# A change to a kernel

A Trainium2 kernel in Tile for eight cores. Each change is traced through the code before it is run; then its result is given, and at the end why.

## The inputs

From the reference program:

~~~python
D_MODEL = 1024
BATCH = 1
SEQ = 1024
DEPTH = 1
GRID_W = 64
CTX_LEN = 256
D_MIX = D_MODEL
D_CONV = D_MIX // 2
CONV_HEADS = 8
CONV_HEAD_DIM = D_CONV // CONV_HEADS
D_CONV_H = (CONV_HEADS // 2) * CONV_HEAD_DIM
D_SSM = D_MIX - D_CONV
SSM_GROUP = 16
SSM_GROUPS = D_SSM // SSM_GROUP
SSM_STATE = 64
D_IN = 3 * D_CONV + D_SSM
D_FF = 2816
N_MOD = 9
EPS = 1e-6
DT_MIN = 1e-3
DT_MAX = 1e-1
kernel_name = "hymba_style_conv_s5_macaron_dit_block"
_drawn_inputs = setup_float32
def setup_float32(seed: int = 0) -> dict:
    key = jax.random.key(0)
    ks = iter(jax.random.split(key, 40))
    f32 = jnp.float32
    def nrm(shape, scale):
        return scale * jax.random.normal(next(ks), shape, f32)
    def gain(shape):
        return 1.0 + nrm(shape, 0.05)
    L = DEPTH
    G, P, H = SSM_GROUPS, SSM_STATE, SSM_GROUP
    return {
        'x': nrm((BATCH, SEQ, D_MODEL), 1.0),
        'c': nrm((BATCH, D_MODEL), 1.0),
        'ctx': nrm((BATCH, CTX_LEN, D_MODEL), 1.0),
        'c_ctx': nrm((D_MODEL,), 1.0),
        'w_ada': nrm((L, D_MODEL, N_MOD * D_MODEL), 0.5 * D_MODEL ** -0.5),
        'b_ada': nrm((L, N_MOD * D_MODEL), 0.02),
        'ffn1_g_pre': gain((L, D_MODEL)),
        'ffn1_g_post': gain((L, D_MODEL)),
        'ffn1_w_gu': nrm((L, D_MODEL, 2 * D_FF), D_MODEL ** -0.5),
        'ffn1_w_down': nrm((L, D_FF, D_MODEL), D_FF ** -0.5),
        'mix_g_pre': gain((L, D_MODEL)),
        'mix_g_post': gain((L, D_MODEL)),
        'w_in': nrm((L, D_MODEL, D_IN), D_MODEL ** -0.5),
        'conv_w': nrm((L, 3, D_CONV), 3 ** -0.5),
        'ssm_lam_re': -0.5 + nrm((L, 2, G, P), 0.01),
        'ssm_lam_im': math.pi * jnp.arange(P, dtype=f32) + nrm((L, 2, G, P), 0.01),
        'ssm_log_dt': jax.random.uniform(next(ks), (L, 2, G), f32, math.log(DT_MIN), math.log(DT_MAX)),
        'ssm_b_re': nrm((L, 2, G, P, H), H ** -0.5),
        'ssm_b_im': nrm((L, 2, G, P, H), H ** -0.5),
        'ssm_c_re': nrm((L, 2, G, H, P), 0.5),
        'ssm_c_im': nrm((L, 2, G, H, P), 0.5),
        'ssm_d': nrm((L, D_SSM), 0.5),
        'w_glu': nrm((L, D_SSM, D_SSM), D_SSM ** -0.5),
        'b_glu': nrm((L, D_SSM), 0.02),
        'w_out': nrm((L, D_MIX, D_MODEL), D_MIX ** -0.5),
        'ffn2_g_pre': gain((L, D_MODEL)),
        'ffn2_g_post': gain((L, D_MODEL)),
        'ffn2_w_gu': nrm((L, D_MODEL, 2 * D_FF), D_MODEL ** -0.5),
        'ffn2_w_down': nrm((L, D_FF, D_MODEL), D_FF ** -0.5),
    }
def setup_float32(seed=0):
    import zlib
    import numpy as np
    out = dict(_drawn_inputs(seed))
    spreads = {}
    factors = {'ctx': 173.64,
     'c_ctx': 41.032,
     'ffn1_g_pre': 4.784,
     'ffn1_g_post': 6.721,
     'mix_g_post': 3.53,
     'ssm_lam_re': 200.0,
     'b_glu': 55.137,
     'ffn2_g_pre': 5.712,
     'ffn2_g_post': 7.574,
     'w_glu': 2.683,
     'ssm_lam_im': 3.648,
     'ssm_log_dt': 4.189,
     'ssm_b_re': 4.015,
     'ssm_b_im': 3.853,
     'ssm_c_re': 4.018,
     'ssm_c_im': 4.025}
    for name, (base, spread) in spreads.items():
        noise = np.random.default_rng([zlib.crc32(name.encode()), seed]).standard_normal(out[name].shape)
        drawn = base * np.exp(spread * noise) if base else spread * noise
        out[name] = jnp.asarray(drawn.astype(out[name].dtype))
    for name, factor in factors.items():
        out[name] = (out[name] * factor).astype(out[name].dtype)
    return out
def setup_inputs():
    return {k: jnp.asarray(v).astype(jnp.bfloat16) for k, v in setup_float32(0).items()}
~~~

## The kernel

This version passes the check below. Parts that the changes do not touch are left out, as marked.

~~~python
import math
import concourse.bass as bass
from concourse import mybir
from concourse.libnrt import CoreAddress, get_dma_mask_from_physical, logical_to_physical_core_id
from concourse.replica_groups import get_hbm_peer
BF = mybir.dt.bfloat16
F32 = mybir.dt.float32
I32 = mybir.dt.int32
AF = mybir.ActivationFunctionType
ALU = mybir.AluOpType
POOL = mybir.EngineType.Pool
P = 128
GROUPS = [list(range(8))]
EPS = 1e-6
MAGIC = 12582912.0
TWO_PI = 2.0 * math.pi
SIN_SCALE = TWO_PI * (1.0 - 3e-7)
NX, NC = 128, 32
NT = NX + NC
FG = [(0, 2), (2, 5), (5, 8), (8, 11)]
def input_shard_spec():
    c8 = ("core_a", "core_b", "hbm")
# ... lines 23 to 37 left out
class Kernel:
    def __init__(self, tc, ins, outs, pool, psum):
        self.tc, self.nc, self.ins, self.out = tc, tc.nc, ins, outs[0]
        self.pool, self.psum = pool, psum
        self.flip = 0
    def sb(self, shape, dtype, name, tag=None, bufs=1):
        if tag is None:
            return self.pool.tile(shape, dtype, name=name)
        return self.pool.tile(shape, dtype, name=name, tag=tag, bufs=bufs)
    def ps(self, shape, dtype, tag):
        return self.psum.tile(shape, dtype, name="ps_" + tag, tag=tag)
    def exchange(self, out, src, kind, pattern):
        with self.tc.collective(replica_groups=GROUPS, shared_outs=[out], sems=1) as cc:
            inc = cc.remote_dma_broadcast_einops(out, src, remote_sem=cc.sems[0], **{kind: pattern})
            cc.wait_inc(cc.sems[0], inc, acquire=[out])
    def to_peer(self, pairs, stream):
        tc = self.tc
        with tc.collective(replica_groups=GROUPS, shared_outs=[o for o, _ in pairs], sems=len(pairs), stream=stream) as cc:
            for arm in tc.SwitchCoreId([POOL], n=128):
                peer = get_hbm_peer(arm.pa)
                for (o, src), sem in zip(pairs, cc.sems):
                    cc.remote_dma(o, src, remote_sem=sem, pid=peer.peer_pid, routing_id=peer.peer_routing_id, dma_engine_mask=peer.peer_dma_mask)
            for (o, _), sem in zip(pairs, cc.sems):
                cc.wait_inc(sem, 16, acquire=[o])
    def rsqrt(self, v, shape, name, out=None):
        nc = self.nc
        y = self.sb(shape, F32, name + "_y")[:]
        t = self.sb(shape, F32, name + "_t")[:]
        nc.vector.tensor_scalar(out=y.bitcast(I32), in0=v.bitcast(I32), scalar1=1, scalar2=None, op0=ALU.arith_shift_right)
        nc.vector.tensor_scalar(out=y.bitcast(I32), in0=y.bitcast(I32), scalar1=-1.0, scalar2=float(0x5F3759DF), op0=ALU.mult, op1=ALU.add)
        for _ in range(2):
            nc.vector.scalar_tensor_tensor(out=t, in0=y, scalar=-0.5, in1=y, op0=ALU.mult, op1=ALU.mult)
            nc.vector.tensor_tensor(out=t, in0=t, in1=v, op=ALU.mult)
            nc.vector.scalar_tensor_tensor(out=y, in0=t, scalar=1.5, in1=y, op0=ALU.add, op1=ALU.mult)
        return y
    def evac(self, out, in_):
        self.flip ^= 1
        if self.flip:
            self.nc.scalar.copy(out=out, in_=in_)
        else:
            self.nc.vector.tensor_copy(out=out, in_=in_)
    def rms_scale(self, out, sums):
        t = self.sb([P, NT], F32, "rms", "rms", 2)[:, 0 : out.shape[-1]]
        self.nc.scalar.activation(out=t, in_=sums, func=AF.Sqrt, scale=1.0 / 1024.0, bias=self.eps[:])
        with self.nc.allow_low_precision(reason="the scale multiplies bf16 activations"):
            self.nc.vector.reciprocal(out=out, in_=t)
    def preload(self, func, after):
        t = self.sb([1, 1], F32, "preload", "preload", 2)
        self.nc.scalar.activation(out=t[:], in_=after, func=func, scale=0.0, bias=self.eps[0:1, :])
    def hold(self, tile_elem, after, engine=None):
        if after is not None:
            (engine or self.nc.gpsimd).tensor_copy(out=tile_elem, in_=after)
    def load_gu(self, name, h, i, after=None, engine=None):
        src = self.ins[name][0].rearrange("(k p) c -> p k c", p=P)
        a, b = FG[i]
        w = self.sb([P, 8, 2, 128 * (b - a)], BF, name + str(i), "gu%d" % i)
        self.hold(w[0:1, 0, 0, 0:1], after, engine)
        for j in range(2):
            self.nc.sync.dma_start(out=w[:, :, j, :], in_=src[:, :, bass.ds(h * 1408 + (j * 2816 + a * 128), 128 * (b - a))])
        return w
    def load_down(self, name, after=None):
        src = self.ins[name][0].rearrange("(f p) c -> p f c", p=P)
        tiles = []
        for i, (a, b) in enumerate(((0, 6), (6, 11))):
            w = self.sb([P, b - a, 1024], BF, name + str(i), "wd%d" % i)
            if i == 0:
                self.hold(w[0:1, 0, 0:1], after)
            self.nc.sync.dma_start(out=w[:], in_=src[:, a:b, :])
            tiles.append(w)
        return tiles
    def gate_up(self, rhs, n, wgu, then=None):
        nc = self.nc
        act = self.sb([P, 11, 2 * NT], BF, "ffn_act", "ffn_act")
        def mm(p, i, f, gu, k, j):
            cs = slice((f - FG[i][0]) * 128, (f - FG[i][0]) * 128 + 128)
            nc.tensor.matmul(p[:], lhsT=wgu[i][:, k, gu, cs], rhs=rhs(k, j), start=k == 0, stop=k == 7)
        def finish(pg, pu, f, cols):
            m = cols.stop - cols.start
            sg = self.sb([P, 2 * NT], BF, "ffn_sg", "ffn_sg", 2)
            nc.scalar.activation(out=sg[:, 0:m], in_=pg[:], func=AF.Silu)
            nc.vector.tensor_tensor(out=act[:, f, cols], in0=sg[:, 0:m], in1=pu[:], op=ALU.mult)
        work = [(0, None, 0)] + [(0, f, 1) for f in range(*FG[0])] + [(i, f, None) for i in (1, 2, 3) for f in range(*FG[i])]
        for step, (i, f, j) in enumerate(work):
            if f is None:
                fs = range(*FG[0])
# ... lines 123 to 138 left out
        self.preload(AF.Sqrt, act[0:1, 10, 0:1])
        return act
    def down_t(self, act, cols, wd, j):
        py = self.ps([P, 2, cols.stop - cols.start], F32, "y")
        for i in range(2):
            d = 2 * j + i
            for f in range(11):
                w = wd[0][:, f] if f < 6 else wd[1][:, f - 6]
                self.nc.tensor.matmul(py[:, i, :], lhsT=w[:, d * 128 : (d + 1) * 128], rhs=act[:, f, cols], start=f == 0, stop=f == 10)
        return py
    def down(self, act, cols, wd, half, plus=None):
        py = self.ps([P, 512], F32, "y")
        for f in range(11):
            w = wd[0][:, f] if f < 6 else wd[1][:, f - 6]
            self.nc.tensor.matmul(py[:], lhsT=act[:, f, cols], rhs=w[:, half * 512 : half * 512 + 512], start=f == 0, stop=f == 10 and not plus)
        if plus:
            self.nc.tensor.matmul(py[:], lhsT=plus[0][:], rhs=plus[1], start=False, stop=True)
        return py
    def add_normed(self, y, gp, x, name):
        nc, sb = self.nc, self.sb
        V = nc.vector
        ss = sb([P, 4], F32, name + "_ss")
        r = sb([P, 2], F32, name + "_r")
        z = sb([P, 2, 512], BF, name + "_z", "r_z")
        o = sb([P, 2, 512], BF, name + "_o", name + "_o")
        ys = [y(0), y(1)]
        for i in range(2):
            sqj = sb([P, 512], BF, name + "_sq", "A", 4)
            nc.scalar.activation(out=sqj[:], in_=ys[1 - i], func=AF.Square, accum_out=ss[:, 1 - i : 2 - i])
            V.tensor_tensor(out=z[:, i], in0=ys[i], in1=gp[:, 512 * i : 512 * i + 512], op=ALU.mult)
        V.tensor_tensor(out=ss[:, 0:1], in0=ss[:, 0:1], in1=ss[:, 1:2], op=ALU.add)
        self.rms_scale(r[:, 0:1], ss[:, 0:1])
        for i in range(2):
            V.scalar_tensor_tensor(out=o[:, i], in0=z[:, i], scalar=r[:, 0:1], in1=x[:, 512 * i : 512 * i + 512], op0=ALU.mult, op1=ALU.add)
            sqj = sb([P, 512], BF, name + "_sq", "A", 4)
            nc.scalar.activation(out=sqj[:], in_=o[:, i], func=AF.Square, accum_out=ss[:, 2 + i : 3 + i])
        V.tensor_tensor(out=ss[:, 2:3], in0=ss[:, 2:3], in1=ss[:, 3:4], op=ALU.add)
        self.rms_scale(r[:, 1:2], ss[:, 2:3])
        return o, r[:, 1:2]
    def spread(self, col, name, tag):
        bc = self.sb([P, 8, P], BF, name, tag)
        self.nc.gpsimd.tensor_copy(out=bc[:], in_=col.unsqueeze(2).to_broadcast([P, 8, P]))
        return bc
    def row_of(self, bc, ident, name):
        nc = self.nc
        o = self.sb([P, 1024], BF, name)
        for half in range(2):
            ps = self.ps([P, 4, P], F32, "u")
            for k in range(4):
                nc.tensor.matmul(ps[:, k, :], lhsT=bc[:, 4 * half + k, :], rhs=ident, start=True, stop=True)
            nc.scalar.copy(out=o[:, 512 * half : 512 * half + 512], in_=ps[:].rearrange("p k d -> p (k d)"))
        return o
    def keep_warm(self, rhs, n):
        p = self.ps([P, rhs.shape[-1]], F32, "g")
        for i in range(n):
            self.nc.tensor.matmul(p[:], lhsT=self.ones[:], rhs=rhs, start=True, stop=True)
    def build(self):
        tc, nc, ins, sb = self.tc, self.nc, self.ins, self.sb
        V = nc.vector
        pid = nc.sync.partition_id()
        hf = pid & 1
        gpid = nc.gpsimd.partition_id()
        ident = sb([P, P], BF, "ident")
        nc.gpsimd.memset(ident[:], 0.0)
        nc.gpsimd.affine_select(out=ident[:], in_=ident[:], pattern=[[-1, P]], base=0, channel_multiplier=1, compare_op=ALU.not_equal, fill=1.0)
        st2 = sb([64, P], BF, "st2")
        V.memset(st2[:], 0.0)
        self.ones = sb([P, P], BF, "ones")
        V.memset(self.ones[:], 1.0)
        self.eps = sb([P, 1], F32, "eps")
        V.memset(self.eps[:], EPS)
        warm = sb([P, 1], F32, "warm")
        nc.scalar.activation(out=warm[:], in_=self.ones[:, 0:1], func=AF.Silu)
        vec = sb([96, P], BF, "vec")
        dtr = sb([4, 2], BF, "dtr")
        wada = sb([P, 9216], BF, "wada", "wada")[:].rearrange("p (g k c) -> p g k c", k=8, g=3)
        wa = ins["w_ada"][0].rearrange("(k p) c -> p k c", p=P)
        a, q = nc.scalar, nc.gpsimd
        a.dma_start(out=st2[0:8, :], in_=ins["c"][0, :].rearrange("(k p) -> k p", p=P))
        a.dma_start(out=st2[8:16, :], in_=ins["c_ctx"][:].rearrange("(k p) -> k p", p=P))
        a.dma_start(out=dtr[:], in_=ins["ssm_log_dt"][0].rearrange("d g -> g d"))
        a.dma_start(out=vec[88:92, :], in_=ins["ssm_lam_re"][0].rearrange("d g p -> g d p"))
        a.dma_start(out=vec[92:96, :], in_=ins["ssm_lam_im"][0].rearrange("d g p -> g d p"))
        xo, xp = sb([P, 1024], BF, "xo", "xo"), sb([P, 1024], BF, "xp", "own")
        cc = sb([64, 1024], BF, "cc", "y")
        nc.sync.dma_start(out=xo[:], in_=ins["x"][0, bass.ds(hf * 128, 128), :])
        nc.sync.dma_start(out=xp[:], in_=ins["x"][0, bass.ds(hf * -128 + 128, 128), :])
        nc.sync.dma_start(out=cc[0:32, :], in_=ins["ctx"][0, bass.ds(hf * 32, 32), :])
        nc.sync.dma_start(out=cc[32:64, :], in_=ins["ctx"][0, bass.ds(hf * -32 + 32, 32), :])
        q.dma_start(out=vec[0:72, :], in_=ins["b_ada"][0, :].rearrange("(k p) -> k p", p=P))
        gains = ["ffn1_g_pre", "ffn1_g_post", "mix_g_pre", "mix_g_post", "ffn2_g_pre", "ffn2_g_post"]
        for i, nm in enumerate(gains[:2]):
            q.dma_start(out=vec[72 + 8 * i : 80 + 8 * i, :], in_=ins[nm][0, :].rearrange("(k p) -> k p", p=P))
        nc.sync.dma_start(out=wada[:, 0], in_=wa[:, :, bass.ds(pid * 384, 384)])
# ... lines 233 to 239 left out
        nc.sync.dma_start(out=st2[24:28, :], in_=ins["ssm_d"][0, :].rearrange("(g h) -> g h", h=16).unsqueeze(1).to_broadcast([4, 8, 16]))
        for i, nm in enumerate(gains[2:]):
            nc.sync.dma_start(out=st2[28 + 8 * i : 36 + 8 * i, :], in_=ins[nm][0, :].rearrange("(k p) -> k p", p=P))
        braw = [sb([P, 4, 16], BF, "braw%d" % i) for i in range(2)]
        craw = [sb([64, 2, 64], BF, "craw%d" % i) for i in range(2)]
        def load_rest():
            wgu1.extend(self.load_gu("ffn1_w_gu", hf, i) for i in (2, 3))
            for i, r in enumerate(("re", "im")):
                for d in range(2):
                    nc.sync.dma_start(out=braw[i][64 * d : 64 * d + 64, :, :], in_=ins["ssm_b_" + r][0, d].rearrange("g p h -> p g h"))
                nc.sync.dma_start(out=craw[i][:], in_=ins["ssm_c_" + r][0].rearrange("d g h p -> (g h) d p"))
            for g in (1, 2):
                nc.sync.dma_start(out=wada[:, g], in_=wa[:, :, bass.ds(pid * 384 + g * 3072, 384)])
            return self.load_down("ffn1_w_down")
        def ada_matmuls(g):
            pa = self.ps([P, 3, 2], F32, "m")
            for i in range(3):
                for k in range(8):
                    nc.tensor.matmul(pa[:, i, :], lhsT=wada[:, g, k, i * 128 : (i + 1) * 128], rhs=cs[:, k, :], start=k == 0, stop=k == 7)
            return pa
        def ada_send(g, pa):
            ma = sb([P, 6], F32, "ma%d" % g)
            V.tensor_copy(out=ma[:], in_=pa[:].rearrange("p i w -> p (i w)"))
            mr = sb([P, 8, 6], F32, "mr%d" % g)
            self.exchange(mr[:], ma[:], "repeat", "R p f -> S p R f")
            return mr
        def ada(g):
            return ada_send(g, ada_matmuls(g))
        def finish_ada(g, mr):
            md[g] = sb([P, 24, 2], F32, "md%d" % g)
            V.tensor_tensor(out=md[g][:], in0=mr[:].rearrange("p r (i w) -> p (r i) w", w=2), in1=vT[:, g * 24 : g * 24 + 24].unsqueeze(2).to_broadcast([P, 24, 2]), op=ALU.add)
        def pre_mods(g, w):
            gs = sb([P, 8], F32, "gs%d%d" % (g, w))
            V.scalar_tensor_tensor(out=gs[:], in0=md[g][:, 8:16, w], scalar=1.0, in1=gcols[2 * g], op0=ALU.add, op1=ALU.mult)
            sh = sb([P, 8], F32, "sh%d%d" % (g, w))
            V.tensor_copy(out=sh[:], in_=md[g][:, 0:8, w])
            return gs, sh
        def post_mods(g, w, scale):
            gp = sb([P, 8], F32, "gp%d%d" % (g, w))
            V.scalar_tensor_tensor(out=gp[:], in0=md[g][:, 16:24, w], scalar=scale, in1=gcols[2 * g + 1], op0=ALU.mult, op1=ALU.mult)
            return gp
        with tc.manual_schedule(engines={mybir.EngineType.PE, mybir.EngineType.DVE, mybir.EngineType.Activation, POOL}):
            self.keep_warm(self.ones[:], 24)
            pt = self.ps([P, 16], BF, "g")
            nc.tensor.transpose(pt[:], st2[0:16, :], ident[0:16, 0:16])
            cs = sb([P, 8, 2], BF, "cs")
            md = [None] * 3
            st3 = sb([4, P], BF, "st3")
            V.tensor_copy(out=st3[:].rearrange("g (d p) -> g d p", d=2), in_=dtr[:].unsqueeze(2).to_broadcast([4, 2, 64]))
            pdt = self.ps([P, 4], BF, "u")
            nc.tensor.transpose(pdt[:], st3[:], ident[0:4, 0:4])
            ss = sb([P, 3], F32, "ss")
            V.memset(ss[:], 1.0)
            rows = [(xo, 128), (xp, 128), (cc, 64)]
            for i, (t, n) in enumerate(rows):
                sqj = sb([P, 1024], BF, "sqj", "A", 4)
                if i == 1:
# ... lines 297 to 304 left out
            pv = self.ps([P, 96], BF, "y")
            nc.tensor.transpose(pv[:], vec[:], ident[0:96, 0:96])
            self.keep_warm(self.ones[:], 14)
            V.tensor_scalar(out=ss[:], in0=ss[:], scalar1=1.0 / 1024.0, scalar2=EPS, op0=ALU.mult, op1=ALU.add)
            rr = self.rsqrt(ss[:], [P, 3], "rr")
            V.tensor_copy(out=vT[:], in_=pv[:])
            pa0 = ada_matmuls(0)
            self.keep_warm(self.ones[:], 6)
            self.ssm_decay(vT, pdt)
            XT = sb([P, 8, 2, NT], BF, "XT", "XT")
            def transpose8(src, n, sink, tags="mm", warm=0):
                for half in range(2):
                    pt = self.ps([P, 4, P], BF, tags[half])
                    for k in range(4):
                        kk = half * 4 + k
                        nc.tensor.transpose(pt[:, k, 0:n], src[0:n, kk * 128 : (kk + 1) * 128], ident[0:n, 0:n])
                    if warm:
                        self.keep_warm(self.ones[:], warm)
                    sink(slice(half * 4, half * 4 + 4), pt)
            xns = []
            for i, (t, n) in enumerate(rows):
                xn = sb([P, 1024], BF, "xn", "A", 4)
                V.tensor_scalar(out=xn[0:n, :], in0=t[0:n, :], scalar1=rr[0:n, i : i + 1], scalar2=None, op0=ALU.mult)
                xns.append(xn)
            mr0 = ada_send(0, pa0)
            wgu1.append(self.load_gu("ffn1_w_gu", hf, 1, mr0[0:1, 0, 0:1]))
            for i, (t, n) in enumerate(rows):
                eng = ("dd", "ad", "ad")[i]
                def sink(k, p):
                    copy = nc.scalar.copy if eng[k.start // 4] == "a" else V.tensor_copy
                    if i < 2:
                        copy(out=XT[:, k, i, NC:NT], in_=p[:])
                    else:
                        copy(out=XT[:, k, :, 0:NC], in_=p[:, :, 0:64].rearrange("p k (j t) -> p k j t", j=2))
                transpose8(xns[i], n, sink, ("my", "um", "yu")[i], 5)
            self.keep_warm(self.ones[:], 6)
            wd1 = load_rest()
            finish_ada(0, mr0)
            gs0x, sh0x = pre_mods(0, 0)
            gs0c, sh0c = pre_mods(0, 1)
            for k in range(8):
                for sl, gs, sh in ((slice(NC, NT), gs0x, sh0x), (slice(0, NC), gs0c, sh0c)):
                    if k in (2, 4, 7):
                        nc.scalar.activation(out=XT[:, k, :, sl], in_=XT[:, k, :, sl], func=AF.Identity, scale=gs[:, k : k + 1], bias=sh[:, k : k + 1])
                    else:
                        V.tensor_scalar(out=XT[:, k, :, sl], in0=XT[:, k, :, sl], scalar1=gs[:, k : k + 1], scalar2=sh[:, k : k + 1], op0=ALU.mult, op1=ALU.add)
            xT = sb([P, 8, NT], BF, "xT")
            gp0, late = [], []
            def small_vectors():
                pt = self.ps([P, 60], BF, "m")
                nc.tensor.transpose(pt[:], st2[0:60, :], ident[0:60, 0:60])
                V.tensor_copy(out=s2T[:], in_=pt[:])
            params = self.ssm_params(ident, vT, s2T, braw, craw)
            part = lambda: next(params, None)
            then = {i: [part] for i in range(1, 12)}
            then[0] = [lambda: gp0.extend(post_mods(0, w, 0.5) for w in (0, 1)), small_vectors, part]
            then[7].append(lambda: late.append(ada(1)))
            then[8].append(lambda: late.append(ada(2)))
            act = self.gate_up(lambda k, j: XT[:, k].rearrange("p j t -> p (j t)") if j is None else XT[:, k, j], NT, wgu1, then)
            (gp0x, gp0c), (mr1, mr2) = gp0, late
            selB, selT = self.selB, self.selT
            snd1 = sb([P, 8, NT], BF, "snd1", "own")
            for j in range(4):
                py = self.down_t(act, slice(NT, 2 * NT), wd1, j)
                self.evac(snd1[:, 2 * j : 2 * j + 2, :], py[:])
                if j == 0:
                    transpose8(xo, 128, lambda k, p: self.evac(xT[:, k, NC:NT], p[:]))
                elif j == 1:
                    transpose8(cc, 32, lambda k, p: self.evac(xT[:, k, 0:NC], p[:, :, 0:32]))
# ... lines 374 to 383 left out
        GP, GS, SH = (sb([P, 8, NT], BF, n) for n in ("GP", "GS", "SH"))
        for t, vx, vc in ((GP, gp0x, gp0c), (GS, gs1x, gs1c), (SH, sh1x, sh1c)):
            nc.gpsimd.tensor_copy(out=t[:, :, NC:NT], in_=vx[:].unsqueeze(2).to_broadcast([P, 8, NX]))
            nc.gpsimd.tensor_copy(out=t[:, :, 0:NC], in_=vc[:].unsqueeze(2).to_broadcast([P, 8, NC]))
        bcs = self.spread(gp1x[:], "gp1bc", "row_bc"), self.spread(gp2x[:], "gp2bc", "xo")
        wi = ins["w_in"][0].rearrange("(k p) c -> p k c", p=P)
        win = [None] * 4
        wglu = None
        def load_win(sec, slot, after=None):
            w = sb([P, 6144 if slot else 4096], BF, "win%d" % sec, "gu%d" % slot)
            self.hold(w[0:1, 0:1], after)
            win[sec] = w[:, 0:4096].rearrange("p (k c) -> p k c", k=8)
            nc.sync.dma_start(out=win[sec], in_=wi[:, :, sec * 512 : sec * 512 + 512])
            return w
        for sec, slot in ((3, 0), (1, 1), (2, 2)):
            load_win(sec, slot)
# ... lines 400 to 403 left out
        nc.sync.dma_start(out=wglu, in_=ins["w_glu"][0].rearrange("(k p) c -> p k c", p=P))
        wout = sb([P, 8, 1024], BF, "wout", "wada")
        self.hold(wout[0:1, 0, 0:1], rc1[0:1, 0, 0:1])
        nc.sync.dma_start(out=wout[:], in_=ins["w_out"][0].rearrange("(k p) c -> p k c", p=P))
        with tc.manual_schedule(engines={mybir.EngineType.PE, mybir.EngineType.DVE, mybir.EngineType.Activation}):
            y1 = sb([P, 8, NT], BF, "y1", "y")
# ... lines 410 to 414 left out
            TH = (slice(0, 80), slice(80, 160))
            tots = [self.ps([P, 80], F32, "m") for _ in TH]
            tot2 = [self.ps([P, 80], F32, "u") for _ in TH]
            def bc(i, t, n=4):
                return r12[:, i, TH[t]].unsqueeze(1).to_broadcast([P, n, 80])
            def add_sums(tot, sq, t, ks):
                for i in ks:
                    nc.tensor.matmul(tot[t][:], lhsT=self.ones[:], rhs=sq[:, i, TH[t]], start=i == 0, stop=i == 7)
            def finish_y(t, j, py):
                k, c = slice(2 * j, 2 * j + 2), TH[t]
                V.tensor_tensor(out=y1[:, k, c], in0=rc1[:, k, c], in1=py[:], op=ALU.add)
                nc.scalar.activation(out=sq[:, k, c], in_=y1[:, k, c], func=AF.Square)
                V.tensor_tensor(out=z[:, k, c], in0=y1[:, k, c], in1=GP[:, k, c], op=ALU.mult)
            def scale(tot, i, t):
                self.rms_scale(r12[:, i, TH[t]], tot[t][:])
            def add_residual(t, j):
                c, k = TH[t], slice(4 * j, 4 * j + 4)
                V.tensor_tensor(out=z[:, k, c], in0=z[:, k, c], in1=bc(0, t), op=ALU.mult)
                V.tensor_tensor(out=x1[:, k, c], in0=z[:, k, c], in1=xT[:, k, c], op=ALU.add)
                nc.scalar.activation(out=sq[:, k, c], in_=x1[:, k, c], func=AF.Square)
                nc.gpsimd.tensor_tensor(out=h[:, k, c], in0=x1[:, k, c], in1=GS[:, k, c], op=ALU.mult)
            def modulated(t):
                c = TH[t]
                V.tensor_tensor(out=h[:, :, c], in0=h[:, :, c], in1=bc(1, t, 8), op=ALU.mult)
                V.tensor_tensor(out=h[:, :, c], in0=h[:, :, c], in1=SH[:, :, c], op=ALU.add)
            def down_own(t, j):
                return self.down_t(act, TH[t], wd1, j)
            for j in range(4):
                py = down_own(0, j)
                finish_y(0, j, py)
                if j:
                    add_sums(tots, sq, 0, (2 * j - 2, 2 * j - 1))
            py = down_own(1, 0)
            add_sums(tots, sq, 0, (6, 7))
            scale(tots, 0, 0)
            finish_y(1, 0, py)
            py = down_own(1, 1)
            finish_y(1, 1, py)
            add_residual(0, 0)
            py = down_own(1, 2)
            finish_y(1, 2, py)
            add_residual(0, 1)
            py = down_own(1, 3)
            finish_y(1, 3, py)
            add_sums(tots, sq, 1, range(8))
            add_sums(tot2, sq, 0, range(8))
            scale(tots, 0, 1)
            pm = self.within_chunk(0)
            add_residual(1, 0)
            add_residual(1, 1)
            scale(tot2, 1, 0)
            modulated(0)
            add_sums(tot2, sq, 1, range(8))
            scale(tot2, 1, 1)
            sndu = sb([64, 8, NT], BF, "sndu", "snd", 2)
            def project_u(t):
                pu = self.ps([P, 4, 80], F32, "y")
                for i in range(4):
                    for k in range(8):
                        nc.tensor.matmul(pu[:, i, :], lhsT=win[3][:, k, 128 * i : 128 * i + 128], rhs=h[:, k, TH[t]], start=k == 0, stop=k == 7)
                return pu
            def split_u(t, pu):
                for b in range(2):
                    (nc.scalar.copy if b else V.tensor_copy)(out=sndu[:, b::2, TH[t]], in_=pu[64 * b : 64 * b + 64])
            pu = project_u(0)
            modulated(1)
            split_u(0, pu)
            split_u(1, project_u(1))
            self.chunk_matrix(pm, ident, s2T, 0)
            rcvu = sb([64, 8, NT], BF, "rcvu", "rcv", 1)
            self.exchange(rcvu[:], sndu[:], "rearrange", "R p S f -> S p R f")
            def w_in_conv(sec, name):
                pc = self.ps([P, 4, NX], F32, "y")
                for a in range(4):
                    for k in range(8):
                        c0 = a * 128
                        nc.tensor.matmul(pc[:, a, :], lhsT=win[sec][:, k, c0 : c0 + 128], rhs=h[:, k, NC:NT], start=k == 0, stop=k == 7)
                o = sb([P, 4, NX], BF, name, "rc" if name == "vv" else name)
                nc.scalar.copy(out=o[:], in_=pc[:])
                return o
            cg = w_in_conv(1, "cg")
            self.preload(AF.Gelu_apprx_tanh, cg[0:1, 0, 0:1])
            Uf = sb([P, 4, 160], BF, "Uf")
            uv = rcvu[:].rearrange("p r (c s) -> p (r c) s", s=8)
            for j in range(2):
                pu = self.ps([P, 2, 160], F32, "m")
                for i in range(2):
                    for s in range(8):
                        nc.tensor.matmul(pu[:, i, :], lhsT=selB[:, 2 * j + i, 112 - 16 * s : 240 - 16 * s], rhs=uv[:, :, s], start=s == 0, stop=s == 7)
                pr = pu[:].rearrange("p i (r c) -> p i r c", c=20)
                g = slice(2 * j, 2 * j + 2)
                nc.scalar.copy(out=Uf[:, g, 0:32].rearrange("p i (r c) -> p i r c", c=4), in_=pr[:, :, :, 0:4])
                V.tensor_copy(out=Uf[:, g, 32:160].rearrange("p i (r c) -> p i r c", c=16), in_=pr[:, :, :, 4:20])
            vs = [self.state_inputs(Uf, j) for j in range(2)]
            t11 = self.rotate(vs[1], 1, 1, nc.gpsimd)
            gs0 = [self.scan(self.rotate(vs[0], 0, i, V), 0, i) for i in range(2)]
            t01 = self.rotate(vs[1], 1, 0, V)
            vv = w_in_conv(2, "vv")
            sndc = sb([64, 8, NX], BF, "sndc", "snd", 2)
            for b in range(2):
                sl = slice(64 * b, 64 * b + 64)
                V.tensor_tensor(out=sndc[:, b::2, :], in0=cg[sl], in1=vv[sl], op=ALU.mult)
            rcvc = sb([64, 18, 64], BF, "rcvc")
            nc.gpsimd.memset(rcvc[:, 0:18:17], 0.0)
            self.exchange(rcvc[:, 1:17].rearrange("p (r a) t -> p r (a t)", r=8), sndc[:], "rearrange", "R p S f -> S p R f")
            st0 = self.unrotate(gs0, 0, nc.gpsimd)
            gs1 = [self.scan(t01, 1, 0), self.scan(t11, 1, 1)]
            st1 = self.unrotate(gs1, 1, V)
            bg = w_in_conv(0, "bg")
            pm = self.within_chunk(1)
            self.chunk_matrix(pm, ident, s2T, 1)
            gp1row, gp2row = (self.row_of(b, ident[:], n) for b, n in zip(bcs, ("gp1row", "gp2row")))
            x1t = sb([P, 1024], BF, "x1t", "xo")
            for half in range(2):
                pt = self.ps([P, 4, P], BF, "m")
                for k in range(4):
                    nc.tensor.transpose(pt[:, k, :], x1[:, 4 * half + k, NC:NT], ident[:])
                nc.scalar.copy(out=x1t[:, 512 * half : 512 * half + 512], in_=pt[:].rearrange("p k d -> p (k d)"))
            yg = sb([P, 4, 128], BF, "ge_y")
            self.readout(Uf, st0, yg, 0)
            sndv = sb([64, 8, NX], BF, "sndv", "snd", 2)
            dg = self.dg
            for half in range(2):
                pc = self.ps([64, 8, 64], F32, "g")
                r0 = 1 + 8 * half
                nc.tensor.matmul(pc[:], lhsT=dg[:, 0, :], rhs=rcvc[:, r0 : r0 + 8, :], start=True, stop=False)
                nc.tensor.matmul(pc[:, :, 1:64], lhsT=dg[:, 1, :], rhs=rcvc[:, r0 : r0 + 8, 0:63], start=False, stop=False)
                nc.tensor.matmul(pc[:, :, 0:63], lhsT=dg[:, 2, :], rhs=rcvc[:, r0 : r0 + 8, 1:64], start=False, stop=False)
                nc.tensor.matmul(pc[:], lhsT=dg[:, 3, :], rhs=rcvc[:, r0 - 1 : r0 + 7, :], start=False, stop=False)
                nc.tensor.matmul(pc[:], lhsT=dg[:, 4, :], rhs=rcvc[:, r0 + 1 : r0 + 9, :], start=False, stop=True)
                if half == 0:
                    self.readout(Uf, st1, yg, 1)
                (V.tensor_copy if half else nc.scalar.copy)(out=sndv[:, 4 * half : 4 * half + 4, :], in_=pc[:].rearrange("p (s a) t -> p s (a t)", a=2))
            rcvv = sb([64, 8, NX], BF, "rcvv")
            self.exchange(rcvv[:], sndv[:], "rearrange", "R p S f -> S p R f")
            sndy = sb([64, 8, NX], BF, "sndy", "snd", 2)
            sy = sndy[:].rearrange("p s (c t) -> p t (s c)", t=8)
            for th in range(2):
                pt = self.ps([64, 4, 128], F32, "u")
                for t in range(4):
                    for g in range(4):
                        nc.tensor.matmul(pt[:, t, :], lhsT=selT[:, 4 * th + t, 48 - 16 * g : 112 - 16 * g], rhs=yg[:, g, :], start=g == 0, stop=g == 3)
                (V.tensor_copy if th else nc.scalar.copy)(out=sy[:, 4 * th : 4 * th + 4, :], in_=pt[:])
            rcvy = sb([64, 8, NX], BF, "rcvy", "rcv", 1)
            self.exchange(rcvy[:], sndy[:], "rearrange", "R p S f -> S p R f")
            wgu2 = [self.load_gu("ffn2_w_gu", hf, i, rcvy[0:1, 0, 0:1]) for i in range(3)]
            mixr = sb([P, 8, NX], BF, "mixr", "mix", 2)
            mixv = sb([P, 8, NX], BF, "mixv", "mix", 2)
            bgl = sb([P, 4], F32, "bgl")
            V.tensor_scalar(out=bgl[:], in0=s2T[:, 16:20], scalar1=0.5, scalar2=None, op0=ALU.mult)
            for b in range(2):
                sl = slice(64 * b, 64 * b + 64)
                V.tensor_copy(out=mixr[sl, 0:4], in_=rcvv[:, b::2])
            V.tensor_tensor(out=mixv[:, 0:4, :], in0=mixr[:, 0:4, :], in1=bg[:], op=ALU.mult)
            po = [self.ps([P, 512], F32, "y") for _ in range(2)]
            def w_out(k):
                for half in range(2):
                    nc.tensor.matmul(po[half][:], lhsT=mixv[:, k], rhs=wout[:, k, half * 512 : half * 512 + 512], start=k == 0, stop=k == 7)
            V.tensor_copy(out=mixr[0:64, 4:8], in_=rcvy[:, 0::2])
            V.tensor_copy(out=mixr[64:128, 4:8], in_=rcvy[:, 1::2])
            sg = sb([P, 4, P], BF, "sig", "A", 4)
            for m in range(4):
                pz = self.ps([P, P], F32, ("g", "u")[m % 2])
                for k in range(4):
                    nc.tensor.matmul(pz[:], lhsT=wglu[:, k, m * 128 : (m + 1) * 128], rhs=mixr[:, 4 + k, :], start=k == 0, stop=k == 3)
                nc.scalar.activation(out=sg[:, m, :], in_=pz[:], func=AF.Tanh, bias=bgl[:, m : m + 1])
                V.scalar_tensor_tensor(out=mixv[:, 4 + m], in0=sg[:, m], scalar=1.0, in1=mixr[:, 4 + m], op0=ALU.add, op1=ALU.mult)
            self.preload(AF.Sqrt, sg[0:1, 3, 0:1])
            for k in range(8):
                w_out(k)
            self.keep_warm(wout[:, 0, 0:512], 20)
            x2, rx2 = self.add_normed(lambda i: po[i][:], gp1row, x1t, "m2")
            self.preload(AF.Silu, rx2[0:1])
            H2 = sb([P, 2, 8, NX], BF, "H2", "XT")
            x2f = x2[:].rearrange("p i d -> p (i d)")
            diag = sb([P, P], BF, "diag")
            V.tensor_scalar(out=diag[:], in0=ident[:], scalar1=rx2, scalar2=None, op0=ALU.mult)
            pts = []
            for half in range(2):
                pt = self.ps([P, 4, P], F32, "m")
                for k in range(4):
                    kk = 4 * half + k
                    nc.tensor.matmul(pt[:, k, :], lhsT=x2f[:, kk * 128 : (kk + 1) * 128], rhs=diag[:], start=True, stop=True)
                pts.append(pt)
            for k in range(4):
                nc.scalar.activation(out=H2[:, 0, k + 4, :], in_=pts[1][:, k, :], func=AF.Identity, scale=gs2x[:, k + 4 : k + 5], bias=sh2x[:, k + 4 : k + 5])
                V.tensor_scalar(out=H2[:, 0, k, :], in0=pts[0][:, k, :], scalar1=gs2x[:, k : k + 1], scalar2=sh2x[:, k : k + 1], op0=ALU.mult, op1=ALU.add)
        self.to_peer([(H2[:, 1], H2[:, 0])], "gather")
        wgu2.append(self.load_gu("ffn2_w_gu", hf, 3, H2[0:1, 1, 0, 0:1]))
        wd2 = self.load_down("ffn2_w_down", H2[0:1, 1, 0, 0:1])
        with tc.manual_schedule(engines={mybir.EngineType.PE}):
            act = self.gate_up(lambda k, j: H2[:, :, k, :] if j is None else H2[:, j, k, :], NX, wgu2)
        snd2 = sb([P, 1024], BF, "snd2", "own")
        for half in range(2):
            py = self.down(act, slice(NX, 2 * NX), wd2, half)
            self.evac(snd2[:, 512 * half : 512 * half + 512], py[:])
        rc2 = sb([P, 1024], BF, "rc2", "rc")
        self.to_peer([(rc2[:], snd2[:])], "f2")
        oall = [sb([P, 7, 512], BF, "oall%d" % i, ("wada", "gu1")[i]) for i in range(2)]
        ss, r = sb([P, 2], F32, "m3_ss"), sb([P, 1], F32, "m3_r")
        z = sb([P, 2, 512], BF, "m3_z", "r_z")
        x3 = sb([P, 2, 512], BF, "x3", "h")
        with tc.manual_schedule(engines={mybir.EngineType.PE, mybir.EngineType.DVE, mybir.EngineType.Activation}):
            pys = []
            for i in range(2):
                py = self.down(act, slice(0, NX), wd2, i, (ident, rc2[:, 512 * i : 512 * i + 512]))
                sqj = sb([P, 512], BF, "m3_sq", "A", 4)
                nc.scalar.activation(out=sqj[:], in_=py[:], func=AF.Square, accum_out=ss[:, i : i + 1])
                if i == 0:
                    V.tensor_tensor(out=z[:, 0], in0=py[:], in1=gp2row[:, 0:512], op=ALU.mult)
            V.tensor_tensor(out=ss[:, 0:1], in0=ss[:, 0:1], in1=ss[:, 1:2], op=ALU.add)
            V.tensor_tensor(out=z[:, 1], in0=py[:], in1=gp2row[:, 512:1024], op=ALU.mult)
            self.rms_scale(r[:], ss[:, 0:1])
            V.scalar_tensor_tensor(out=x3[:, 0], in0=z[:, 0], scalar=r[:], in1=x2[:, 0], op0=ALU.mult, op1=ALU.add)
            zs = sb([P, 512], BF, "m3_zs", "A", 4)
            nc.scalar.mul(zs[:], z[:, 1], r[:])
            V.tensor_tensor(out=x3[:, 1], in0=zs[:], in1=x2[:, 1], op=ALU.add)
        rows = [self.out[0, :, 512 * i : 512 * i + 512].rearrange("(r t) d -> t r d", t=128) for i in range(2)]
        with tc.collective(replica_groups=GROUPS, shared_outs=[o[:] for o in oall], sems=2, stream="out") as cc:
            for arm in tc.SwitchCoreId([POOL, mybir.EngineType.SP], n=128):
# ... lines 635 to 638 left out
                if rank == 0:
                    cc.wait_entry_barrier(synchronizes=[o[:] for o in oall])
                    for i in range(2):
                        nc.sync.dma_start(out=rows[i][:, 0], in_=x3[:, i])
                for i, (o, sem) in enumerate(zip(oall, cc.sems)):
                    if rank:
                        cc.remote_dma(o[:, rank - 1], x3[:, i], remote_sem=sem, pid=first.pnc, routing_id=first.rid, dma_engine_mask=masks[rank])
# ... lines 646 to 648 left out
    def ssm_decay(self, vT, pdt):
        nc, sb = self.nc, self.sb
        G = nc.gpsimd
        dt, self.a, self.b = (sb([P, 4], F32, "p_" + n) for n in ("dt", "a", "b"))
        kv = self.kv = sb([P, 11], F32, "kv")
        G.iota(kv[0:64, 0:9], pattern=[[1, 9]], base=0, channel_multiplier=0, allow_small_or_imprecise_dtypes=True)
        G.iota(kv[64:128, 0:9], pattern=[[-1, 9]], base=8, channel_multiplier=0, allow_small_or_imprecise_dtypes=True)
        G.memset(kv[:, 9:10], 1.0)
        G.memset(kv[:, 10:11], 8.0)
# ... lines 658 to 664 left out
    def ssm_params(self, ident, vT, s2T, braw, craw):
        nc, sb = self.nc, self.sb
        V = nc.vector
        def tt(o, a, b, op):
            V.tensor_tensor(out=o, in0=a, in1=b, op=op)
        def ts(o, a, s1, s2, o0, o1):
            V.tensor_scalar(out=o, in0=a, scalar1=s1, scalar2=s2, op0=o0, op1=o1) if s2 is not None else V.tensor_scalar(out=o, in0=a, scalar1=s1, scalar2=None, op0=o0)
        self.selB = sb([64, 4, 240], BF, "selB")
        nc.gpsimd.memset(self.selB[:], 0.0)
        nc.gpsimd.tensor_copy(out=self.selB[:, :, 112:128], in_=ident[0:64, 0:64].rearrange("p (g h) -> p g h", g=4))
        self.selT = sb([P, 8, 112], BF, "selT")
        nc.gpsimd.memset(self.selT[:], 0.0)
        nc.gpsimd.tensor_scalar(out=self.selT[:, :, 48:64], in0=ident[:].rearrange("p (t h) -> p t h", t=8), scalar1=0.5, scalar2=None, op0=ALU.mult)
        dg = self.dg = sb([64, 5, 64], BF, "dg")
        cw = sb([64, 5], F32, "cw")
# ... lines 680 to 683 left out
        for i in range(5):
            V.tensor_scalar(out=dg[:, i, :], in0=ident[0:64, 0:64], scalar1=cw[:, i : i + 1], scalar2=None, op0=ALU.mult)
        yield
        lr, li = vT[:, 88:92], vT[:, 92:96]
        s4 = lambda n: sb([P, 4], F32, "p_" + n)
        a, b, mag = self.a, self.b, self.mag
        def frac(dst, src, add, scratch=None):
            t = scratch if scratch is not None else sb(list(dst.shape), F32, "fr%d" % self.nfr, "fr%d" % dst.shape[-1], 1)
            self.nfr += 1
            if add:
                ts(dst, src, add, None, ALU.add, None)
            elif dst is not src:
                V.tensor_copy(out=dst, in_=src)
            ts(t[:], dst, MAGIC, None, ALU.add, None)
            ts(t[:], t[:], MAGIC, None, ALU.subtract, None)
            tt(dst, dst, t[:], ALU.subtract)
# ... lines 700 to 714 left out
        tanh_a, sh2 = s4("tha"), s4("sh2")
        nc.scalar.activation(out=tanh_a[:], in_=a[:], func=AF.Tanh, scale=0.5)
        nc.scalar.activation(out=sn[:], in_=fs[:], func=AF.Sin, scale=SIN_SCALE)
        nc.scalar.activation(out=cs[:], in_=fc[:], func=AF.Sin, scale=SIN_SCALE)
        nc.scalar.activation(out=sh2[:], in_=phs[:], func=AF.Sin, scale=SIN_SCALE / 2.0)
        nv = sb([P, 160], F32, "nv")
        nc.gpsimd.iota(nv[:], pattern=[[1, 160]], base=0, channel_multiplier=0, allow_small_or_imprecise_dtypes=True)
        self.rho = sb([P, 4, 160], F32, "rho")
        nc.gpsimd.tensor_copy(out=self.rho[:], in_=mag[:, :, 10:11].to_broadcast([P, 4, 160]))
        nc.gpsimd.memset(self.rho[:, :, 0:1], 0.0)
        self.Z = sb([P, 4, 240], BF, "Zr"), sb([P, 4, 240], BF, "Zi")
        W = self.W = [sb([P, 4, 17, 16], BF, "W%d" % i) for i in range(2)]
# ... lines 727 to 735 left out
        yield
        nc.scalar.activation(out=self.sinT[:], in_=f1[:], func=AF.Sin, scale=SIN_SCALE)
        nc.scalar.activation(out=self.nsinT[:], in_=f1[:], func=AF.Sin, scale=-SIN_SCALE)
        frac(f2[:], np_[:], 0.25, f0)
# ... lines 740 to 774 left out
        C = []
# ... lines 776 to 781 left out
        def products(lre, lim, x, y, nm):
            bl = lambda t: t.unsqueeze(3).to_broadcast([P, 4, 9, 16])
            bx = lambda t: t[:].unsqueeze(2).to_broadcast([P, 4, 9, 16])
            q = [sb([P, 4, 9, 16], F32, "cm_%s%d" % (nm, i), "A", 4) for i in range(4)]
            for i, (l, v) in enumerate(((lre, x), (lim, y), (lim, x), (lre, y))):
                V.tensor_tensor(out=q[i][:], in0=bl(l), in1=bx(v), op=ALU.mult)
            return q
        yield
        F, B = slice(0, 64), slice(64, 128)
# ... lines 791 to 819 left out
        yield
    def within_chunk(self, half):
        Zr, Zi = self.Z
        pm = self.ps([P, 2, P], F32, "g")
        for gg in range(2):
            g = 2 * half + gg
            for s in range(8):
                for i, (z, w) in enumerate(((Zr, self.W[0]), (Zi, self.W[1]))):
                    self.nc.tensor.matmul(pm[:, gg, :], lhsT=z[:, g, 112 - 16 * s : 240 - 16 * s], rhs=w[:, g, 8 - s : 16 - s, :].rearrange("p t h -> p (t h)"), start=s == 0 and i == 0, stop=s == 7 and i == 1)
        return pm
    def chunk_matrix(self, pm, ident, s2T, half):
        if half == 0:
            self.M = self.sb([P, 4, P], BF, "Mx")
        for gg in range(2):
            g = 2 * half + gg
            self.nc.vector.scalar_tensor_tensor(out=self.M[:, g, :], in0=ident[:], scalar=s2T[:, 24 + g : 25 + g], in1=pm[:, gg, :], op0=ALU.mult, op1=ALU.add)
    def state_inputs(self, Uf, j):
        nc, sb = self.nc, self.sb
# ... lines 838 to 849 left out
    def rotate(self, v, j, i, E):
        gs = slice(2 * j, 2 * j + 2)
        ta, tb = (self.sb([P, 2, 160], BF, "rot%d%d%s" % (i, j, n), "rot", 8) for n in "ab")
        E.tensor_tensor(out=ta[:], in0=v[i][:], in1=self.cosT[:, gs], op=ALU.mult)
        E.tensor_tensor(out=tb[:], in0=v[1 - i][:], in1=(self.nsinT if i else self.sinT)[:, gs], op=ALU.mult)
        E.tensor_tensor(out=ta[:], in0=ta[:], in1=tb[:], op=ALU.add)
        return ta
    def scan(self, t, j, i):
        g = self.sb([P, 2, 160], BF, "gs%d%d" % (i, j))
        fl = lambda x: x.rearrange("p g n -> p (g n)")
        self.nc.vector.tensor_tensor_scan(out=fl(g[:]), data0=fl(self.rho[:, 2 * j : 2 * j + 2]), data1=fl(t[:]), initial=0.0, op0=ALU.mult, op1=ALU.add)
        return g
    def unrotate(self, gs, j, E):
        p = self.sb([P, 4, 2, 128], BF, "prd%d" % j, ("n_pr", "r_z")[j])
        gr, gi = (g[:, :, 31:159] for g in gs)
        co, si, ns = (t[:, 2 * j : 2 * j + 2, 31:159] for t in (self.cosT, self.sinT, self.nsinT))
        for i, (a, b) in enumerate(((gr, co), (gi, ns), (gr, si), (gi, co))):
            E.tensor_tensor(out=p[:, i], in0=a, in1=b, op=ALU.mult)
        return p
    def readout(self, Uf, st, yg, j):
        nc = self.nc
        py = self.ps([P, 2, 128], F32, "y")
        for gg in range(2):
            g = 2 * j + gg
            nc.tensor.matmul(py[:, gg, :], lhsT=self.M[:, g, :], rhs=Uf[:, g, 32:160], start=True, stop=False)
            for i in range(4):
                w = self.W[i // 2]
                nc.tensor.matmul(py[:, gg, :], lhsT=w[:, g, 9:17].rearrange("p t h -> p (t h)"), rhs=st[:, i, gg, :], start=False, stop=False)
                nc.tensor.matmul(py[:, gg, :], lhsT=w[:, g, 0:8].rearrange("p t h -> p (t h)"), rhs=st[:, i, gg, ::-1], start=False, stop=i == 3)
        nc.scalar.activation(out=yg[:, 2 * j : 2 * j + 2, :], in_=py[:], func=AF.Gelu_apprx_tanh)
def kernel(tc, ins, outs):
    with tc.tile_pool(name="sb", bufs=1) as pool, tc.tile_pool(name="ps", bufs=2, space=bass.MemoryType.PSUM) as psum:
        with tc.manual_schedule(engines={mybir.EngineType.SP}):
            Kernel(tc, ins, outs, pool, psum).build()
~~~

## The check

Each version is built for the chip and then run in the instruction-level simulator with its race detector on. The run must end, and the outputs must be finite and agree with the reference within bounds. A version can fail by a data race, a semaphore race, a deadlock, NaN or inf, wrong values, a read of memory that it has not written, or a refusal by the build. The simulator fills memory that was never written with NaN and refuses most reads of bytes that still belong to an earlier tile. Tile gives a tile its slot at its first write; tiles of one tag take their slots in the order in which the code first writes them, while other ready work may be reordered; a deadlock over slots is found when the kernel is built.

## Change 1, to the kernel above

~~~diff
--- before.py
+++ after.py
@@ -179,14 +179,18 @@
         bc = self.sb([P, 8, P], BF, name, tag)
         self.nc.gpsimd.tensor_copy(out=bc[:], in_=col.unsqueeze(2).to_broadcast([P, 8, P]))
         return bc
-    def row_of(self, bc, ident, name):
-        nc = self.nc
+    def row_sums(self, bc, ident, tag):
+        halves = []
+        for half in range(2):
+            ps = self.ps([P, 4, P], F32, tag)
+            for k in range(4):
+                self.nc.tensor.matmul(ps[:, k, :], lhsT=bc[:, 4 * half + k, :], rhs=ident, start=True, stop=True)
+            halves.append(ps)
+        return halves
+    def row_of(self, halves, name):
         o = self.sb([P, 1024], BF, name)
-        for half in range(2):
-            ps = self.ps([P, 4, P], F32, "u")
-            for k in range(4):
-                nc.tensor.matmul(ps[:, k, :], lhsT=bc[:, 4 * half + k, :], rhs=ident, start=True, stop=True)
-            nc.scalar.copy(out=o[:, 512 * half : 512 * half + 512], in_=ps[:].rearrange("p k d -> p (k d)"))
+        for half, ps in enumerate(halves):
+            self.nc.scalar.copy(out=o[:, 512 * half : 512 * half + 512], in_=ps[:].rearrange("p k d -> p (k d)"))
         return o
     def keep_warm(self, rhs, n):
         p = self.ps([P, rhs.shape[-1]], F32, "g")
@@ -459,10 +463,10 @@
             add_sums(tots, sq, 1, range(8))
             add_sums(tot2, sq, 0, range(8))
             scale(tots, 0, 1)
+            scale(tot2, 1, 0)
             pm = self.within_chunk(0)
             add_residual(1, 0)
             add_residual(1, 1)
-            scale(tot2, 1, 0)
             modulated(0)
             add_sums(tot2, sq, 1, range(8))
             scale(tot2, 1, 1)
@@ -520,11 +524,9 @@
             st0 = self.unrotate(gs0, 0, nc.gpsimd)
             gs1 = [self.scan(t01, 1, 0), self.scan(t11, 1, 1)]
             st1 = self.unrotate(gs1, 1, V)
-            bg = w_in_conv(0, "bg")
             pm = self.within_chunk(1)
             self.chunk_matrix(pm, ident, s2T, 1)
-            gp1row, gp2row = (self.row_of(b, ident[:], n) for b, n in zip(bcs, ("gp1row", "gp2row")))
-            x1t = sb([P, 1024], BF, "x1t", "xo")
+            x1t = sb([P, 1024], BF, "x1t", "own")
             for half in range(2):
                 pt = self.ps([P, 4, P], BF, "m")
                 for k in range(4):
@@ -558,6 +560,8 @@
             rcvy = sb([64, 8, NX], BF, "rcvy", "rcv", 1)
             self.exchange(rcvy[:], sndy[:], "rearrange", "R p S f -> S p R f")
             wgu2 = [self.load_gu("ffn2_w_gu", hf, i, rcvy[0:1, 0, 0:1]) for i in range(3)]
+            bg = w_in_conv(0, "bg")
+            gp1row = self.row_of(self.row_sums(bcs[0], ident[:], "g"), "gp1row")
             mixr = sb([P, 8, NX], BF, "mixr", "mix", 2)
             mixv = sb([P, 8, NX], BF, "mixv", "mix", 2)
             bgl = sb([P, 4], F32, "bgl")
@@ -582,7 +586,7 @@
             self.preload(AF.Sqrt, sg[0:1, 3, 0:1])
             for k in range(8):
                 w_out(k)
-            self.keep_warm(wout[:, 0, 0:512], 20)
+            self.keep_warm(wout[:, 0, 0:512], 16)
             x2, rx2 = self.add_normed(lambda i: po[i][:], gp1row, x1t, "m2")
             self.preload(AF.Silu, rx2[0:1])
             H2 = sb([P, 2, 8, NX], BF, "H2", "XT")
@@ -590,6 +594,7 @@
             diag = sb([P, P], BF, "diag")
             V.tensor_scalar(out=diag[:], in0=ident[:], scalar1=rx2, scalar2=None, op0=ALU.mult)
             pts = []
+            gp2 = self.row_sums(bcs[1], ident[:], "y")
             for half in range(2):
                 pt = self.ps([P, 4, P], F32, "m")
                 for k in range(4):
@@ -599,6 +604,7 @@
             for k in range(4):
                 nc.scalar.activation(out=H2[:, 0, k + 4, :], in_=pts[1][:, k, :], func=AF.Identity, scale=gs2x[:, k + 4 : k + 5], bias=sh2x[:, k + 4 : k + 5])
                 V.tensor_scalar(out=H2[:, 0, k, :], in0=pts[0][:, k, :], scalar1=gs2x[:, k : k + 1], scalar2=sh2x[:, k : k + 1], op0=ALU.mult, op1=ALU.add)
+            gp2row = self.row_of(gp2, "gp2row")
         self.to_peer([(H2[:, 1], H2[:, 0])], "gather")
         wgu2.append(self.load_gu("ffn2_w_gu", hf, 3, H2[0:1, 1, 0, 0:1]))
         wd2 = self.load_down("ffn2_w_down", H2[0:1, 1, 0, 0:1])
~~~

### Trace

1. The diff, hunk by hunk.
 - `row_of` is split. `row_sums(bc, ident, tag)` fills two [P,4,P] F32 PSUM tiles of a given tag, and `row_of(halves, name)` copies them to a [P,1024] BF tile.
 - `scale(tot2, 1, 0)` moves up before `within_chunk(0)`. It touches tag `rms`, `r12[:,1,0:80]` and PSUM tag `u`.
 - `bg = w_in_conv(0, "bg")` and both row computations leave the place after `unrotate(gs1, 1, V)`. `x1t` moves from tag `xo` to tag `own`.
 - `bg` and `gp1row` (PSUM `g`) reappear after the `wgu2` loads.
 - `keep_warm` falls from 20 to 16 matmuls.
 - `gp2 = self.row_sums(bcs[1], ident[:], "y")` is added before the `pts` loop.
 - `gp2row` is copied out after the H2 writes.

2. `row_sums` and `row_of`: each half is 4 × 128 fp32 = 512 columns, 2048 bytes, exactly one bank. Four matmuls each with `start=True, stop=True` go to columns 0:128, 128:256, 256:384 and 384:512. The Trainium skill's PSUM page says `first_mm` clears bits over the whole bank but not data, so earlier columns keep their sums, and none is accumulated again. Operands are bf16 `bc` and `ident`, and ScalarE reads PSUM legally. Both halves now live at once, which needs two slots; the pool has `bufs=2`. Fits exactly.

3. Does the early `scale(tot2, 1, 0)` read a total before it exists? `add_sums(tot2, sq, 0, range(8))` stands two lines above, with start at i == 0 and stop at i == 7, so tot2[0] is complete in program order and Tile adds the PE-to-ACT wait. Its `sq[:, :, 0:80]` holds the x1 squares, since `add_residual(0, 0)` and `(0, 1)` came earlier. The write to `r12[:,1,0:80]` is first read by `modulated(0)`, still later. `add_residual(1, *)` reads `r12[:,0,80:160]`, another index. The `rms` tag has two slots: `scale(tots,0,1)` takes one, this call the other, and each is freed by its reciprocal. Nothing waits on a later instruction.

4. Tag `own` for `x1t`. Printed users in order: `xp` (2048 bytes), `snd1` (8 × 160 × 2 = 2560), now `x1t` (2048), then `snd2` (2048). The slot stays 2560 bytes. Is `snd1` done with? Its send lies in left-out lines, but `rc1` is consumed in `finish_y`, and Tile releases `snd1` only after its accessors. Is `x1t` still needed when `snd2` arrives? Its last read is in `add_normed`, `in1=x[...]`; `snd2` is first written after the second gate_up, whose input H2 derives from that very result. The `snd2` write waits on a release that cannot depend on it.

5. Tag `xo`: `xo`, then `gp2bc`. Previously `x1t` overwrote that slot after `row_of` had read gp2bc. With `x1t` gone, is anything printed still written there before the late `row_sums(bcs[1])`? No; no printed tile follows `gp2bc` on `xo`. `gp1bc` is alone on `row_bc`. The retag is what keeps the late read valid.

6. Late `bg`: operands are `win[0]`, `h[:, k, NC:NT]` and PSUM `y`. `h` is last written by `modulated(1)`; the printed next user of tag `h` is `x3`, at the very end. The slot of `win[0]` is in left-out lines (400 to 403). Printed sections 3, 1 and 2 hold gu0, gu1 and gu2.
 Suppose `win[0]` shared one of the slots that `wgu2` takes: could the move deadlock? The hold on GpSimd would wait for the bg matmuls. Those need only win[0], h, and a `y` slot freed by a Gelu, none of which needs wgu2. Gate 2's chunk 3 load comes later still, held by H2, which descends from bg. No cycle is visible on either assumption.

7. `bg` output: `nc.scalar.copy(out=o[:], in_=pc[:])` precedes `mixv[:, 0:4, :] = mixr * bg` in program order, so the name and the bytes exist before the read. `state_inputs` and others do not mention it. The move removes PE work from before `within_chunk(1)`; that function's own waits (Z, W, tag `g`) are its own.

8. PSUM `y` order: readout 0, readout 1, bg `pc`, po[0], po[1], gp2 half 0, gp2 half 1, then the final downs. Two slots. `pc` waits for Gelu 0, po[0] for Gelu 1, and po[1] for the bg copy. On ACT, the bg copy comes before all Tanh calls, while `w_out` comes after the glu matmuls, so the copy is never behind something that needs po[1].
 gp2 half 0 waits for po[0]: its readers are a Square and the `z` multiply in `add_normed`. Those stand before gp2 on ACT and DVE and depend on the w_out matmuls only, plus `gp1row`, already copied. Half 1 is the same with po[1]. After `row_of(gp2, ...)` the slots go free; `down` follows. PE cannot be blocked for ever at gp2, since no instruction on which it waits needs a later matmul.

9. PSUM `g` order: pm of within_chunk(1), conv pc 0, pc 1, gp1 half 0, gp1 half 1, pz m=0, pz m=2, keep_warm. gp1 half 0 needs the `nc.scalar.copy` of conv half 0, which follows readout 1's Gelu on ACT. Gp1 half 1 needs the DVE copy of half 1. pz m=0 needs the gp1 half 0 copy, which is ahead of the Tanh on ACT. Tag `u` loses four tiles: its order becomes pt th 0, th 1, pz m=1, pz m=3. All proceed in order.

10. `gp2row` late copy: ACT issues it after four Identity activations. These need `pts`, whose matmuls follow gp2 on PE and need `diag` on DVE. PSUM `m` has two slots for the two pts, freed by x1t's copies. No loop. gp2row is read only by the final `z` multiplies. If the part of gate_up that is left out uses `y`, it waits for the copy, which needs nothing from gate_up.

11. `gp1row` must precede `add_normed`: its copies come before the glu loop, and the read is `gp[:, 512*i : ...]`. `keep_warm(…, 16)` only drops repeated `start=True` matmuls into a tile nobody reads.

12. Weighing: no step found a lost wait, a cycle, or a changed value. No semaphore or collective is altered, and the SBUF total does not grow. The riskiest access is gp2 reading `gp2bc` in slot `xo` after the normalisation; it is closed by `x1t = sb([P, 1024], BF, "x1t", "own")`. The `y` slots reused by gp2 are closed by the reads in `add_normed`. The left-out slot of `win[0]` leaves some doubt. The forecast is a pass.

Verdict before the run: it passes the check (chance of passing: 91 in 100).

### Result

The version passed the check.

## Why change 1 passed

A near version deadlocked:

~~~text
concourse.bass_interp.DeadlockException: Deadlock detected!
Tile x1t_1871 (needed by I-1877, InstTensorCopy from kernel.py::534) is waiting for a slot of tag 'xo' of pool 'sb' (bufs=1); all of that tag's slots are held by gp2bc_1098.
If the tiles on a line above must be live at the same time, raise bufs= for their tag or give some of them another tag.
Core 0, ins I-1883, InstTensorCopy from kernel.py::534 deadlocked waiting for instruction I-1877, InstTensorCopy from kernel.py::534 to start in instruction I-1883
Core 0, ins I-1904, InstActivation from kernel.py::885 deadlocked waiting for instruction I-1883, InstTensorCopy from kernel.py::534 to start in instruction I-1904
[cut]
~~~

From that version to this one:

~~~diff
--- before.py
+++ after.py
@@ -527,5 +527,5 @@
             pm = self.within_chunk(1)
             self.chunk_matrix(pm, ident, s2T, 1)
-            x1t = sb([P, 1024], BF, "x1t", "xo")
+            x1t = sb([P, 1024], BF, "x1t", "own")
             for half in range(2):
                 pt = self.ps([P, 4, P], BF, "m")
~~~

The place that could most easily have broken is slot `xo`, which has one buffer (`bufs=1` in the near version's message). The change moves the last read of `gp2bc` down to `gp2 = self.row_sums(bcs[1], ident[:], "y")`, and that read comes to stand behind the copies into `x1t`: on ACT the Gelu of `readout` is queued after those copies (in the message, `I-1904` waits for `I-1883`), and the matmuls that read its `yg` stand before `gp2` on PE.

With `x1t` still on `xo`, its first write needs `gp2bc` released, the release needs the `gp2` matmuls, and they stand on PE behind the matmuls that read `yg`, which is written by the Gelu held up behind the `x1t` copies. The message states the first half: `x1t_1871` waits for `xo`, "all of that tag's slots are held by gp2bc_1098". The rule comes from the message and the code: a single slot passes on only when its holder's last reader has run, so that reader must not come after the newcomer's first write in a chain of waits.

The line that prevents it is `x1t = sb([P, 1024], BF, "x1t", "own")`. On `own` the printed earlier tiles are `xp` and `snd1`, and the later one is `snd2`. The send of `snd1` lies in left-out lines ahead of `x1t`, and the pass shows that its slot comes free; `snd2` is written after the second `gate_up`, after the last read of `x1t`.

On a chip. No chip run of this version is shown, and a pass in the simulator leaves that open.

The trace in hindsight. Step 5 decided it, with step 4 for the new slot: "The retag is what keeps the late read valid." It asked whether `x1t` would overwrite `gp2bc`; the near run shows that the slot wait would stop the build in a deadlock instead.

Step 2's count holds: "which needs two slots; the pool has `bufs=2`. Fits exactly". Step 9's "Tag `u` loses four tiles: its order becomes pt th 0, th 1" is right too for the stretch it covers; `tot2` and setup tiles use `u` earlier.

Steps 4 and 6 rested partly on left-out lines (the release of `snd1`, the slot of `win[0]`). Step 4's appeal to `rc1` does not help: by the pattern of `rc2` and `snd2`, `rc1` holds what the peer sent, so its use does not show that this core's own send of `snd1` is over. The pass settles for the simulator that neither blocks.

To carry over. When a change moves the last read of a tile later in a `bufs=1` tag, list the tiles that take the slot afterwards and check that none must be written before that read can run; otherwise give one of them a tag whose holder is already finished.
